# A change to a kernel

A Trainium2 kernel in Tile. Each change is traced through the code before it is run; then its result is given, and at the end why.

## The inputs

From the reference program:

~~~python
D_MODEL = 1024
BATCH = 1
SEQ = 128
DEPTH = 4
DEC_BATCH = 1
DEC_SEQ = 256
PAST_LEN = 128
GRID_W = 64
N_MIXERS = 4
HEAD_DIM = 64
ROPE_THETA = 10000.0
Q_BLOCK = 128
WINDOW = 128
EPS = 1e-6
NEG_INF = -1e30
A_HEADS = D_MODEL // (2 * HEAD_DIM)
A_VDIM = 2 * HEAD_DIM
GQA_HEADS = D_MODEL // HEAD_DIM
GQA_KV_HEADS = GQA_HEADS // 4
GQA_GROUP = GQA_HEADS // GQA_KV_HEADS
D_KDIM = 128
D_HEADS = D_MODEL // D_KDIM
D_VDIM = D_MODEL // D_HEADS
D_FDIM = D_HEADS * D_KDIM
CHUNK = 64
D_FF = -(-8 * D_MODEL // (3 * 256)) * 256
N_LAYERS_A = (DEPTH + 3) // 4
N_LAYERS_B = (DEPTH + 2) // 4
N_LAYERS_C = (DEPTH + 1) // 4
N_LAYERS_D = DEPTH // 4
kernel_name = 'hybrid_diffusion_prefix_trunk_step'
~~~

The reference program's inputs, by name, type and shape:

~~~text
x_prompt: float32 [1, 128, 1024]
x_sample: float32 [1, 256, 1024]
c: float32 [1, 1024]
cache_a_k: float32 [1, 1, 128, 16, 64]
cache_a_v: float32 [1, 1, 128, 8, 128]
cache_b_k: float32 [1, 1, 128, 4, 64]
cache_b_v: float32 [1, 1, 128, 4, 64]
cache_c_k: float32 [1, 1, 128, 4, 64]
cache_c_v: float32 [1, 1, 128, 4, 64]
state_d: float32 [1, 1, 2, 8, 128, 128]
c_ctx: float32 [1024]
norm_mix: float32 [4, 1024]
norm_ffn: float32 [4, 1024]
w_ada: float32 [4, 1024, 6144]
b_ada: float32 [4, 6144]
w_ffn_gate: float32 [4, 1024, 2816]
w_ffn_up: float32 [4, 1024, 2816]
w_ffn_down: float32 [4, 2816, 1024]
w_qkv_a: float32 [1, 1024, 3072]
w_o_a: float32 [1, 1024, 1024]
qn_a: float32 [1, 64]
kn_a: float32 [1, 64]
subln_a: float32 [1, 128]
lam_q1_a: float32 [1, 64]
lam_k1_a: float32 [1, 64]
lam_q2_a: float32 [1, 64]
lam_k2_a: float32 [1, 64]
w_qkv_b: float32 [1, 1024, 1536]
w_o_b: float32 [1, 1024, 1024]
qn_b: float32 [1, 64]
kn_b: float32 [1, 64]
sink_b: float32 [1, 16]
w_qkv_c: float32 [1, 1024, 1536]
w_o_c: float32 [1, 1024, 1024]
qn_c: float32 [1, 64]
kn_c: float32 [1, 64]
w_in_d: float32 [1, 1024, 5120]
w_o_d: float32 [1, 1024, 1024]
gn_d: float32 [1, 128]
lb_logits_d: float32 [2, 4, 1024]
~~~

## The kernel

This version passes the check below. Parts that the changes do not touch are left out, as marked.

~~~python
from contextlib import ExitStack, contextmanager, nullcontext
import numpy as np
import concourse.bass as bass
import concourse.tile as tile
from concourse import mybir
from concourse._compat import with_exitstack
F32 = mybir.dt.float32
F32R = mybir.dt.float32r
BF16 = mybir.dt.bfloat16
AF = mybir.ActivationFunctionType
ALU = mybir.AluOpType
AX = mybir.AxisListType
PSUM = bass.MemoryType.PSUM
D = 1024
KC = 8
TOK = 384
NP = 128
DFF = 2816
HALF = 11
EPS = 1e-6
UC = 1024
NX = TOK + 2
LOOKM = (3,3,3,4)
LOOKW = (3,4,4)
LOOKF = (4,4,4,4)
RAW_BUFS = 4
W_BUFS = 5
ADA_BUFS = 3
ADA_GROUPS = (1, 0, 2, 4, 3, 5)
SCALE_PE = (0, 1, 2)
PACE = ((0, 1, 2, 3),) * 3
LIM0 = 42
WARM = 16
DMAQ = "aawaawaacw"
PSCH = (4,4,5,5,5,6,6,7,7,7,8,8,9,9,9,10,10)
ILN = (0,0,0,0,0,1,1,2)
POPS = 2
IL0 = (0,0,0,0,0,0,1,0)
ADA_PE = ((4, 0), (4, 1), (4, 3), (4, 4), (4, 5), (4, 7), (3, 0), (3, 1), (3, 3), (3, 4), (3, 5), (3, 7))
ADA_QKV = ((0, 0, 1, 0, 0, 0, 1, 0),) * 4
ADA_A = (((0.5,1),),((0.5,1),),((1.6,2),),(),((0.5,1),),((1.6,2),))
HOLD = 7
ADA_PRIO = -100
HCOL = (0, 1024, 2048, 4096)
SPLIT_PRIO = -100
ADL = 2
FIN = ((1, 1.4), (1, 3.05), (2, 1.15), (2, 1.25), (2, 1.4), (2, 1.6))
EV = (4, 6)
# ... lines 49 to 55 stand in the diff
DBANKS = dict(acc=(4, 5, 1, 2, 3), tr=(7, 0, 6))
RMS_AT = 1
ATT_A = (2, 3, 1, 1, 2, 1, 0)
ATT_B = (3, 4, 2, 1, 1, 3, 0)
LN_EXP = "natural_log_exp_and_others"
SILU = "silu_and_others"
SIGM = "sigmoid_and_others"
def wo_first(li):
    return 5 if li == 3 else 4
def wo_order(li):
    n = wo_first(li)
    if li < 3:
        return [(k, d) for k in range(KC) for d in range(n)] + [(k, d) for d in range(n, 8) for k in range(KC)]
    last = KC - 1
    order = [(k, d) for k in range(last) for d in range(n)] + [(k, n) for k in range(last)]
    return order + [(last, d) for d in range(n + 1)] + [(k, d) for d in range(n + 1, 8) for k in range(KC)]
def hgrn_order():
    n = 8 - LATE
    seq = [(h, i) for h in range(n) for i in range(4)]
    return seq + [(h, i) for h in range(n, 8) for i in range(3)] + [(h, 3) for h in range(n, 8)]
def down_order():
    last = HALF - 1
    order = [(k, d) for d in (0, 1) for k in range(last)] + [(last, 0), (last, 1)]
    return order + [(k, d) for d in range(2, 8) for k in range(HALF)]
def slice_cols(li):
    if li == 0:
        return [0, 1536, 512, 2560]
    if li == 3:
        return [3072, 3584]
    return [0, 1024, 512]
def block_list():
    out = []
    for li in range(4):
        if li == 0:
            out += [("in", 0, k, c0, 512) for k in range(KC) for c0 in (2048, 1024)]
        if li == 3:
            out += [("in", li, k, c0, 128) for k in range(KC) for c0 in HCOL]
        for c0 in slice_cols(li):
            for k in range(KC):
                out.append(("in", li, k, c0, 512))
        if li == 3:
            for h, i in hgrn_order()[4:]:
                for k in range(KC):
                    out.append(("in", li, k, HCOL[i] + h * 128, 128))
        for k, d in wo_order(li):
            out.append(("o", li, k, d * 128, 128))
        for half in range(2):
            f0 = half * HALF
            rest = f0
            if half == 0:
                rest = f0 + 4
                for f in (f0, f0 + 2):
                    for k in range(KC):
                        for j in (f, f + 1):
                            out.append(("gate", li, k, j * 128, 128))
                            out.append(("up", li, k, j * 128, 128))
            for f in range(rest, f0 + HALF):
                for m in ("gate", "up"):
                    for k in range(KC):
                        out.append((m, li, k, f * 128, 128))
            for k, d in down_order():
                out.append(("down", li, f0 + k, d * 128, 128))
    return out
def ada_list():
    out = []
    for c in range(8):
        out += [(0, 0, c, True), (0, 1, c, c in SCALE_PE)]
    out += [(0, g, c, (g, c) in ADA_PE) for g in ADA_GROUPS[2:] for c in range(8)]
    return out + [(li, g, c, False) for li in (1, 2, 3) for g in ADA_GROUPS for c in range(8)]
@with_exitstack
def trunk(ctx: ExitStack, tc: tile.TileContext, a):
    nc = tc.nc
    V, S, G, T = nc.vector, nc.scalar, nc.gpsimd, nc.tensor
    const = ctx.enter_context(tc.tile_pool(name="const", bufs=1))
    big = ctx.enter_context(tc.tile_pool(name="big", bufs=1))
    wp = ctx.enter_context(tc.tile_pool(name="wp", bufs=W_BUFS))
    wk = ctx.enter_context(tc.tile_pool(name="wk", bufs=5))
    sm = ctx.enter_context(tc.tile_pool(name="sm", bufs=4))
    ada_ctx = ctx.enter_context(ExitStack())
    adap = ada_ctx.enter_context(tc.tile_pool(name="adap", bufs=1))
    pp = ctx.enter_context(tc.tile_pool(name="pp", bufs=1, space=PSUM))
# ... lines 137 to 149 left out
    def bank(kind="acc"):
# ... lines 151 to 153 left out
    def tbank():
        return bank("tr")
# ... lines 156 to 174 left out
    n_units = sum(b[4] for b in blocks) // UC
    st = dict(dma=0, split=0, blk=0, col=0, raw={}, hi={}, lo={}, look=3)
    def w_dma():
# ... lines 178 to 181 left out
        t = wp.tile([128, UC], F32, name="raw", tag="raw", bufs=RAW_BUFS)
# ... lines 183 to 191 left out
        S.copy(out=hi, in_=st["raw"][u])
# ... lines 193 to 219 left out
    def mod_tile(li):
        if li not in mods:
            mods[li] = sm.tile([128, 48, 2], F32, name="mod", tag="mod", bufs=2)
        return mods[li]
    dram = ctx.enter_context(tc.tile_pool(name="dram", bufs=1, space=bass.MemoryType.DRAM))
# ... lines 225 to 230 left out
        ad.update(pool=pool, cond=t, junk=pool.tile([128, UC], BF16, name="junk3"), load=192)
        while ada_dma():
            pass
    def ada_dma():
# ... lines 235 to 242 left out
        else:
            ad["held"] += 1
            t = ad["pool"].tile([128, D], F32, name="ada", tag="ada", bufs=ADA_BUFS)
# ... lines 246 to 248 left out
    def ada_finish(li, g):
        m = mod_of(li, g)
        V.tensor_tensor(out=m, in0=m, in1=bada[:, li, g * 8:g * 8 + 8].unsqueeze(2).to_broadcast([128, 8, 2]),
                        op=ALU.add)
        if g in (1, 4):
            V.scalar_tensor_tensor(out=m, in0=m, scalar=1.0,
                                   in1=norms[:, li, g // 4, :].unsqueeze(2).to_broadcast([128, 8, 2]),
                                   op0=ALU.add, op1=ALU.mult)
    def ada_parts():
# ... lines 258 to 268 left out
        def reduce(j):
            V.tensor_tensor_reduce(out=ad["junk"], in0=raw, in1=ad["cond"][:, j, :], op0=ALU.mult, op1=ALU.add,
# ... lines 271 to 273 left out
        def product():
            t = tbank()
            for k in range(KC):
                r = k % 4 * 32
                T.matmul(out=t[r:r + 32, 0:128], lhsT=condP[:, k, :], rhs=raw[:, k * 128:k * 128 + 128],
                         start=k < 4, stop=k >= 4)
            row = wk.tile([128, 128], F32, name="row", tag="row", bufs=1)
# ... lines 281 to 283 left out
        def turn(row):
            t = tbank()
            T.matmul(out=t[:, 0:2], lhsT=row, rhs=quarter, start=True, stop=True)
# ... lines 287 to 295 left out
    def ada_step(n=1):
        for _ in range(n):
# ... lines 298 to 301 left out
    def ada_until(li, g):
        end = max(i for i, e in enumerate(adas) if e[:2] == (li, g)) + 1
# ... lines 304 to 307 left out
    def rsqrt_parts(out, ss, scale, alloc):
# ... lines 309 to 312 left out
        def newton():
            V.tensor_scalar(out=v2, in0=ss, scalar1=-0.5 * scale, scalar2=-0.5 * EPS, op0=ALU.mult, op1=ALU.add)
            V.tensor_tensor(out=v2, in0=v2, in1=ln, op=ALU.mult)
            V.tensor_tensor(out=v2, in0=v2, in1=ln, op=ALU.mult)
            V.scalar_tensor_tensor(out=out, in0=v2, scalar=1.5, in1=ln, op0=ALU.add, op1=ALU.mult)
        return root, newton
    def rsqrt(out, ss, scale, shape, alloc):
        for part in rsqrt_parts(out, ss, scale, alloc):
            part()
    def mm3(out, lh, ll, rh, rl, start, stop):
        T.matmul(out=out, lhsT=lh, rhs=rh, start=start, stop=False)
        T.matmul(out=out, lhsT=lh, rhs=rl, start=False, stop=False)
        T.matmul(out=out, lhsT=ll, rhs=rh, start=False, stop=stop)
    nrm = {}
    def track(d):
        if d == 0:
            nrm["acc"] = wk.tile([128, TOK], F32, name="sqa", tag="sqa", bufs=1)
# ... lines 330 to 332 left out
        S.activation(out=sq, in_=x[:, d, :], func=AF.Square)
        V.tensor_tensor(out=nrm["acc"], in0=nrm["acc"], in1=sq, op=ALU.add)
    def x_update(d, ps, gate):
        for c0, c1, j in ((0, NP, 0), (NP, TOK, 1)):
            V.scalar_tensor_tensor(out=x[:, d, c0:c1], in0=ps[:, c0:c1], scalar=gate[:, d, j:j + 1],
                                   in1=x[:, d, c0:c1], op0=ALU.mult, op1=ALU.add)
    def pair(c, rows, lows):
# ... lines 340 to 343 left out
        row = rows[:, c % 2, :, :]
        n = 1 + (c in SCALE_PE)
        m = mod_tile(0)
        bank = [None]
# ... lines 348 to 351 left out
        def product():
            t = bank[0] = tbank()
            for g in range(n):
                for k in range(KC):
                    p = k % 4 * 32
                    T.matmul(out=t[p:p + 32, g * 128:g * 128 + 128], lhsT=condP[:, k, :],
                             rhs=raw[g][:, k * 128:k * 128 + 128], start=k < 4, stop=k >= 4)
            S.copy(out=row[:, 0:n, :], in_=t[:, 0:n * 128].rearrange("p (g n) -> p g n", g=n))
            if n == 1:
                for j in range(2):
                    V.tensor_tensor_reduce(out=junk, in0=raw[1], in1=condb[:, j, :], op0=ALU.mult, op1=ALU.add,
# ... lines 363 to 366 left out
        def turn():
            t = bank[0][:, 256:260]
            for g in range(n):
                T.matmul(out=t[:, 2 * g:2 * g + 2], lhsT=row[:, g, :], rhs=quarter, start=True, stop=True)
            V.tensor_copy(out=m[:, c:8 * n:8, :], in_=t[:, 0:2 * n].rearrange("p (g j) -> p g j", g=n))
            V.tensor_tensor(out=m[:, c:16:8, :], in0=m[:, c:16:8, :],
                            in1=bada[:, 0, c:16:8].unsqueeze(2).to_broadcast([128, 2, 2]), op=ALU.add)
            V.scalar_tensor_tensor(out=m[:, 8 + c, :], in0=m[:, 8 + c, :], scalar=1.0,
                                   in1=norms[:, 0, 0, c:c + 1].to_broadcast([128, 2]), op0=ALU.add, op1=ALU.mult)
        return product, turn
    def first_products(att, aside):
# ... lines 378 to 385 left out
        S.activation(out=condP[:, :, 0:2], in_=condT, func=AF.Silu)
        S.activation(out=crow, in_=crow, func=AF.Silu)
# ... lines 388 to 392 left out
        for _ in range(WARM):
            T.matmul(out=idle[:, 0:128], lhsT=ones, rhs=ones, start=True, stop=True)
        V.reduce_sum(out=quarter, in_=ident.rearrange("p (j i) -> p i j", i=32)[:, 0:2, :], axis=AX.X)
        ss = tbank()[:, :TOK]
        for c in range(KC):
            S.activation(out=sq[:, c, :], in_=x[:, c, :], func=AF.Square)
            if c % 2:
                V.tensor_tensor(out=sq[:, c, :], in0=sq[:, c - 1, :], in1=sq[:, c, :], op=ALU.add)
                T.matmul(out=ss, lhsT=ones, rhs=sq[:, c, :], start=c == 1, stop=c == KC - 1)
        r = wk.tile([128, TOK], F32, name="rn", tag="rn", bufs=1)
# ... lines 403 to 421 left out
        def products(k, i):
            wh, wl = take("in", 0, k, (2048, 1024)[i], 512, look=0 if k < KC - 1 else None)
            for p, (xs, ws) in enumerate(((hh, wh), (hh, wl), (hl, wh))):
                for t in range(3):
                    T.matmul(out=ps[3 * i + t], lhsT=xs[:, k, t * 128:t * 128 + 128], rhs=ws,
# ... lines 427 to 459 left out
    def modulated(c, r, sc, sh, hh, hl):
# ... lines 461 to 466 left out
        for c0, c1, j in ((0, NP, 0), (NP, TOK, 1)):
            ins = V.scalar_tensor_tensor(out=hl[:, c, c0:c1], in0=xr[:, c0:c1], scalar=sh[:, c, j:j + 1],
                                         in1=hh[:, c, c0:c1].bitcast(F32), op0=ALU.add, op1=ALU.subtract)
        if c == HOLD:
            hold["ada"] = ins.ins
    class Norm:
# ... lines 473 to 491 left out
        def rms(self):
            ss = tbank()[:, :TOK]
            T.matmul(out=ss, lhsT=ones, rhs=nrm["acc"], start=True, stop=True)
            self.r = wk.tile([128, TOK], F32, name="rn", tag="rn", bufs=1)
# ... lines 496 to 498 left out
        def scaled(self, ps):
            b = sm.tile([128, 2], F32, name="bx", tag="bx", bufs=8)
# ... lines 501 to 509 left out
    def proj_slices(li, hh, hl, cols, post, ids, step, pend=(), pops=1):
        pend = list(pend)
        for i, c0 in cols:
            ps = [bank_at(j) for j in ids[i]]
            for k in range(KC):
                step(i, k)
                for _ in range(pops):
# ... lines 517 to 519 left out
                for t in range(3):
                    c = slice(t * 128, t * 128 + 128)
                    T.matmul(out=ps[t], lhsT=hh[:, k, c], rhs=wh, start=k == 0, stop=False)
                    T.matmul(out=ps[t], lhsT=hh[:, k, c], rhs=wl, start=False, stop=False)
                for t in range(3):
                    c = slice(t * 128, t * 128 + 128)
                    T.matmul(out=ps[t], lhsT=hl[:, k, c], rhs=wh, start=False, stop=k == KC - 1)
# ... lines 527 to 531 left out
    def early(li, nd, ps, weights, hh, hl, step=0):
        todo = list(range(KC))
        for k in range(KC):
            for f, (wh, wl) in enumerate(weights(k)):
# ... lines 536 to 538 left out
            if k >= RMS_AT + 1:
                for _ in range(2):
# ... lines 541 to 543 left out
    def w_o(li, oh, ol, late):
# ... lines 545 to 551 left out
        for k, d in wo_order(li):
# ... lines 553 to 556 left out
            if d == n - 1 and k < KC:
                if k % 2:
                    ada_step(1)
                for _ in range(-(-len(late) // max(1, KC - 1 - k))):
# ... lines 561 to 570 left out
    def ffn(li, nd, pool):
        hh, hl = (pool.tile([128, KC, NX], F32R, name=n, tag=n) for n in ("fhh", "fhl"))
        gate = mod_of(li, 5)
        for half in range(2):
# ... lines 575 to 592 left out
            def evac_early(j, gp, up):
# ... lines 594 to 596 left out
                for c0, c1, j2 in ((0, NP, 0), (NP, TOK, 1)):
                    V.scalar_tensor_tensor(out=g[:, c0:c1], in0=u[:, c0:c1], scalar=bu[:, j2:j2 + 1],
                                           in1=g[:, c0:c1], op0=ALU.add, op1=ALU.mult)
# ... lines 600 to 613 left out
            for j in range(rest, HALF):
                ps = [bank() for _ in range(2)]
                for m, name in enumerate(("gate", "up")):
# ... lines 617 to 626 left out
            for k, d in down_order():
# ... lines 628 to 631 left out
                if k < HALF - 1:
                    continue
# ... lines 634 to 643 left out
    def attn_layer(li, att, nd):
# ... lines 645 to 663 left out
        def keys():
            return (big.tile([128, nkc, 512], F32, name="kT", tag="fh"),
                    big.tile([128, 4, vw], F32, name="vt", tag="fl"))
# ... lines 667 to 679 left out
        def load_caches():
            nc.sync.dma_start(out=kT[:, :, 0:128], in_=a["ck" + n])
            nc.sync.dma_start(out=vt[:, 0, :], in_=a["cv" + n])
        def prepare():
# ... lines 684 to 688 left out
            if diff:
                for i in range(2):
                    V.tensor_tensor_reduce(out=junk[:, 0:64], in0=lamv[:, 2 * i, :], in1=lamv[:, 2 * i + 1, :],
                                           op0=ALU.mult, op1=ALU.add, scale=1.0, scalar=0.0,
# ... lines 693 to 695 left out
                V.tensor_scalar(out=lam[:, 3:4], in0=lam[:, 2:3], scalar1=0.8 - 0.6, scalar2=-1.0,
                                op0=ALU.add, op1=ALU.mult)
                V.tensor_scalar(out=subg, in0=subg, scalar1=0.8, scalar2=None, op0=ALU.mult)
            if li == 1:
                V.tensor_copy(out=mk[:, 2, :], in_=ident)
                both = work()
                rest, part = both[:, 0:16], both[:, 16:32]
                V.tensor_copy(out=rest, in_=sink)
                for j in range(3):
                    V.tensor_copy(out=sink3, in_=rest)
                    if j == 0:
                        V.tensor_scalar(out=part, in0=sink3, scalar1=ident[:, 0:1], scalar2=None, op0=ALU.mult)
                    else:
                        V.scalar_tensor_tensor(out=part, in0=sink3, scalar=ident[:, j:j + 1], in1=part,
                                               op0=ALU.mult, op1=ALU.add)
                    V.tensor_tensor(out=rest, in0=rest, in1=sink3, op=ALU.subtract)
                V.tensor_copy(out=sink3, in_=part)
        def tiny():
            return sm.tile([128, 24], F32, name="tn", tag="tn", bufs=4)
        KPOS = (384, 128, 256)
        def post_norm(ps, which, col, nh, tchunk, copied=False):
# ... lines 717 to 722 left out
            def square(t):
                if t == 0:
                    xs["ss"] = sm.tile([128, 3, 8], F32, name="ss", tag="ss", bufs=2)
# ... lines 726 to 735 left out
            def norm():
                xs["r"] = sm.tile([128, 24], F32, name="rq", tag="rq", bufs=2)
# ... lines 738 to 747 left out
            def rot(t):
                def go():
# ... lines 750 to 767 left out
                    V.tensor_tensor(out=xh, in0=t1[:, :w], in1=t2[:, :w], op=ALU.add)
                return go
            def turn(t):
                def go():
                    tb = tbank()
                    nt = nh // 2
                    for j in range(nt):
                        T.transpose(tb[:, j * 128:j * 128 + 128], xs[t][:, j * 128:j * 128 + 128], ident)
# ... lines 776 to 792 left out
        def put_v(ps, c0, o, w):
            def go():
                for t in range(3):
                    S.copy(out=vt[:, VPOS[t], o:o + w], in_=ps[t][:, c0:c0 + w])
                nc.gpsimd.dma_start(out=a["v" + n][:, o:o + w], in_=vt[:, 3, o:o + w])
# ... lines 798 to 806 left out
        events, state, out, last = {}, {}, {}, [None]
        def at(e, rank, f, *args):
            events.setdefault(e, []).append((rank, len(events.get(e, [])), f, args))
        TORD = (1, 2, 0)
        def stats_of(c):
            if ("st", c) not in state:
                state["st", c] = sm.tile([128, 8, 6], F32, name="ast", tag="ast", bufs=3)
            return state["st", c]
        def scores(i, c, t):
# ... lines 816 to 818 left out
            maps = [bank("s") for _ in range(2)]
            for m, ps in enumerate(maps):
                lo = 64 * m
                T.matmul(out=ps[:, :nk], lhsT=qT[lo:lo + 64, c, t * 128:t * 128 + 128],
                         rhs=kT[lo:lo + 64, kc, k0:k0 + nk], start=True, stop=not masked)
            if masked:
                o = 256 if t == 1 else 128
                for ps in maps:
                    T.matmul(out=ps[:, o:o + 128], lhsT=mk[:, 2, :], rhs=mk[:, t - 1, :], start=False, stop=True)
            if li == 1:
                for m, ps in enumerate(maps):
                    hn = c // 4 * 8 + m * 4 + c % 4
                    T.matmul(out=ps[:, nk:nk + 1], lhsT=onesb, rhs=sink3[:, hn:hn + 1], start=True, stop=True)
            state["s", i] = [ps[:, :nk + (li == 1)] for ps in maps]
        def maxima(m, i, c, t):
            j, ps = 2 * t + m, state["s", i][m]
            V.tensor_reduce(out=stats_of(c)[:, 0, j:j + 1], in_=ps, op=ALU.max, axis=AX.X, negate=True)
        def exps(i, c, t):
            st_ = stats_of(c)
            state["p", i] = []
            for m, ps in enumerate(state.pop(("s", i))):
# ... lines 840 to 843 left out
                state["p", i].append(p[:, :w - (li == 1)])
        def inverse(i, c, t):
            j = slice(2 * t + int(diff), 2 * t + 2)
# ... lines 847 to 851 left out
        def combine(i, c, t):
            p = state["p", i]
            V.scalar_tensor_tensor(out=p[0], in0=p[1], scalar=stats_of(c)[:, 2, 2 * t:2 * t + 1], in1=p[0],
                                   op0=ALU.mult, op1=ALU.add)
        def divide(m, i, c, t):
            p, j = state["p", i][m], 2 * t + m
            last[0] = V.tensor_scalar(out=p, in0=p, scalar1=stats_of(c)[:, 2, j:j + 1], scalar2=None, op0=ALU.mult)
        def turn_p(i, c, t):
            p = state.pop(("p", i))
            w = 128 if t == 0 else TOK
            if diff:
                tb = tbank()
                for j in range(w // 128):
                    T.transpose(tb[:, j * 128:j * 128 + 128], p[0][:, j * 128:j * 128 + 128], ident)
                pt = att.tile([128, TOK], F32, name="pt", tag="pt", bufs=3)
                S.copy(out=pt[:, :w], in_=tb[:, :w])
                state["pt", i] = pt
                return
            if t == 0:
                tb = tbank()
                for m in range(2):
                    T.transpose(tb[:, m * 128:m * 128 + 128], p[m], ident)
                pt = att.tile([128, 256], F32, name="ptp", tag="ptp", bufs=2)
                S.copy(out=pt, in_=tb[:, :256])
                state["pt", i] = [pt[:, m * 128:m * 128 + 128] for m in range(2)]
                return
            if t == 1:
                state["pts", c] = [att.tile([128, 3, 256], F32, name="pts", tag="pts", bufs=2) for _ in range(2)]
            state["pt", i] = state["pts", c]
            for m in range(2):
                tb = tbank()
                for j in range(3):
                    T.transpose(tb[:, j * 128:j * 128 + 128], p[m][:, j * 128:j * 128 + 128], ident)
                S.copy(out=state["pts", c][m][:, :, (t - 1) * 128:t * 128],
                       in_=tb[:, :TOK].rearrange("p (k q) -> p k q", q=128))
        def pv(i, c, t):
            pt = state.pop(("pt", i))
            if ("o", c) not in state:
                state["o", c] = bank("o")
            o = state["o", c]
            if diff:
                kcs = (3,) if t == 0 else (0, 1, 2)
                for j, kc in enumerate(kcs):
                    T.matmul(out=o[:, t * 128:t * 128 + 128], lhsT=pt[:, j * 128:j * 128 + 128],
                             rhs=vt[:, kc, c * 128:c * 128 + 128], start=j == 0, stop=j == len(kcs) - 1)
# ... lines 897 to 899 left out
            for kc in (3,) if t == 0 else range(3):
                for m in range(2):
                    g = c // 4 * 2 + m
                    rows, vc = slice(m * 64, m * 64 + 64), slice(g * 64, g * 64 + 64)
                    if t == 0:
                        T.matmul(out=o[rows, 0:128], lhsT=vt[:, 3, vc], rhs=pt[m], start=True, stop=True)
                    else:
                        T.matmul(out=o[rows, 128:384], lhsT=vt[:, kc, vc], rhs=pt[m][:, kc, :],
                                 start=kc == 0, stop=kc == 2)
        def finish(c):
            o = state.pop(("o", c))[:, :TOK]
            st_ = state.pop(("st", c))
            if not diff:
                S.copy(out=out["oh"][:, c, :], in_=o)
                state["f", c] = o
                return
            osb = att.tile([128, TOK], F32, name="osb", tag="osb", bufs=2)
# ... lines 917 to 919 left out
            state["f", c] = o, st_, osb
        def finish_low(c):
            V.tensor_tensor(out=out["ol"][:, c, :], in0=state.pop(("f", c)), in1=out["oh"][:, c, :].bitcast(F32),
                            op=ALU.subtract)
        def finish_2(step, c):
            o, st_, osb = state["f", c]
# ... lines 926 to 929 left out
            elif step == 1:
                V.scalar_tensor_tensor(out=v, in0=ssq, scalar=1.0 / 128, in1=v, op0=ALU.mult, op1=ALU.add)
# ... lines 932 to 937 left out
            elif step == 4:
                V.scalar_tensor_tensor(out=y, in0=u, scalar=1.5, in1=y, op0=ALU.add, op1=ALU.mult)
            else:
# ... lines 941 to 943 left out
                state["osb", c] = osb
        def turn_o(c):
            oh, ol = out["oh"], out["ol"]
            osb = state.pop(("osb", c))
            tb = tbank()[:, :TOK]
            for t in range(3):
                T.transpose(tb[:, t * 128:t * 128 + 128], osb[:, t * 128:t * 128 + 128], ident)
# ... lines 951 to 968 left out
        for i, (c, t) in enumerate(items):
            args = (i, c, t)
            at(i, 0, scores, *args)
            if diff:
                at(i + 1, RK[0], inverse, *args)
                at(i, RK[1], maxima, 0, *args)
                at(i + 1, RK[2], coefficient, *args)
                at(i, RK[3], maxima, 1, *args)
                at(i + 1, RK[4], combine, *args)
                at(i, 3, exps, *args)
                for rank, what in ADA_A[i % len(ADA_A)]:
                    at(i, rank, fill, what)
                at(i + int(RK[6] < 0), abs(RK[6]), fill_end)
            else:
                at(i + 1, 1, maxima, 0, *args)
                at(i + 1, 1.1, maxima, 1, *args)
                at(i + 1, 3, exps, *args)
                at(i + cl, 3.1, inverse, *args)
                for m in range(2):
                    at(i + cl, 3.2, divide, m, *args)
            at(i + tl, r0 + 4, turn_p, *args)
            at(i + pl, r0 + 5, pv, *args)
            if i % 3 == 2:
                at(i + pl, r0 + 6, finish, c)
                if not diff:
                    at(i + pl + 1, 3.3, finish_low, c)
                if diff:
                    f = i + pl
                    for step_, (e, r) in enumerate(FIN):
                        at(f + e, r, finish_2, step_, c)
                    at(f + FIN[-1][0] + 1, r0 + 4.5, turn_o, c)
        place = [0]
        def advance():
            e = place[0]
            place[0] += 1
            for _, _, f, args in sorted(events.pop(e, []), key=lambda x: x[:2]):
                f(*args)
            return e
        if diff:
            banks(tr=(6, 7))
            with tc.manual_schedule(engines={mybir.EngineType.PE, mybir.EngineType.DVE}):
                hh, hl, ps = first_products(att, load_small)
            kT, vt = keys()
            qT = att.tile([128, KC, TOK], F32, name="qT", tag="qT")
            def step(i, k):
# ... lines 1014 to 1016 left out
                if i == 3:
                    for _ in range(IL0[k]):
# ... lines 1019 to 1024 left out
            pend = proj_slices(li, hh, hl, list(enumerate(slice_cols(li))), post, ids, step, pend)
        else:
            kT, vt = keys()
# ... lines 1028 to 1042 left out
            def turn_in():
                tm.extend(bank_at(i) for i in (3, 4, 5))
                for t in range(3):
                    for b in range(4):
                        T.transpose(tm[t][:, b * 128:b * 128 + 128], fm[b][:, t * 128:t * 128 + 128], ident)
            def step(i, k):
# ... lines 1049 to 1052 left out
                if i == 2:
                    for _ in range(ILN[k]):
# ... lines 1055 to 1062 left out
            pend = proj_slices(li, hh, hl, list(enumerate(rest, 1)), post, ids, step, pend, POPS)
# ... lines 1064 to 1070 left out
        for _ in range(n0):
            pend.pop(0)()
        with tc.manual_schedule(engines={mybir.EngineType.PE, mybir.EngineType.DVE}) if man else nullcontext():
            while place[0] < n_items + 1:
                i = advance()
                for _ in range(i % pend_at == 0 if diff else PSCH.count(i)):
# ... lines 1077 to 1086 left out
    def hgrn_layer(li, dp, nd):
        st["look"] = LOOKM[3]
        vt = dp.tile([128, 3, D], F32, name="vd", tag="vd")
        lbt = dp.tile([128, 2, 4, 8], F32, name="lbt", tag="lbt")
        nc.sync.dma_start(out=lbt, in_=a["lb"])
        rst = dp.tile([128, 2, TOK], F32, name="rst", tag="rst")
        nc.sync.dma_start(out=rst, in_=a["reset"])
        tri = dp.tile([128, 2, 64], F32, name="tri", tag="tri")
        nc.sync.dma_start(out=tri, in_=a["tri"])
        gn = dp.tile([128, 1], F32, name="gn", tag="gn")
        nc.sync.dma_start(out=gn, in_=a["gn"])
        attm = [dp.tile([128, 3, 128], F32, name=f"attm{d}", tag=f"attm{d}") for d in range(2)]
        for d in range(2):
            G.memset(attm[d], 0.0)
        mx = dp.tile([128, 2, 8], F32, name="mx", tag="mx")
        lb = dp.tile([128, 2, 8], F32, name="lbv", tag="lbv")
        oml = dp.tile([128, 2, 8], F32, name="oml", tag="oml")
        V.tensor_tensor(out=mx, in0=lbt[:, :, 0, :], in1=lbt[:, :, 1, :], op=ALU.max)
# ... lines 1105 to 1108 left out
        S.activation(out=lbt, in_=lbt, func=AF.Exp)
        V.tensor_tensor(out=mx, in0=lbt[:, :, 0, :], in1=lbt[:, :, 1, :], op=ALU.add)
        for i in (2, 3):
            V.tensor_tensor(out=mx, in0=mx, in1=lbt[:, :, i, :], op=ALU.add)
        V.reciprocal(out=mx, in_=mx)
        for i in range(4):
            V.tensor_tensor(out=lbt[:, :, i, :], in0=lbt[:, :, i, :], in1=mx, op=ALU.mult)
        V.tensor_tensor(out=lb, in0=lbt[:, :, 0, :], in1=lbt[:, :, 1, :], op=ALU.add)
        for i in (2, 3):
            V.tensor_tensor(out=lb, in0=lb, in1=lbt[:, :, i, :], op=ALU.add)
        V.tensor_tensor(out=lb, in0=lb, in1=lbt[:, :, 0, :], op=ALU.subtract)
        V.tensor_scalar(out=oml, in0=lb, scalar1=-1.0, scalar2=1.0, op0=ALU.mult, op1=ALU.add)
        def post(i, ps):
            def go(t):
                return lambda: S.copy(out=vt[:, t, i * 512:i * 512 + 512], in_=ps[t])
# ... lines 1124 to 1128 left out
        hs = {0: {i: nd.shifted(p) for i, p in enumerate(ps)}}
# ... lines 1130 to 1134 left out
        for f in proj_slices(li, hh, hl, list(enumerate(slice_cols(li))), post, ids, step):
# ... lines 1136 to 1139 left out
        def tiny():
            return sm.tile([128, 24], F32, name="tn", tag="tn", bufs=4)
        def tmp(tag, bufs):
            return dp.tile([128, TOK], F32, name=tag, tag=tag, bufs=bufs)
# ... lines 1144 to 1150 left out
        def gate_sig(h):
            gt = hs[h]["gt"] = tmp("gt", max(2, LATE))
# ... lines 1153 to 1155 left out
            V.scalar_tensor_tensor(out=gt, in0=hs[h][3], scalar=gn[:, 0:1], in1=gt, op0=ALU.mult, op1=ALU.mult)
        def last_gates():
            S.preload_act_table_set(SIGM)
            for h in range(8 - LATE, 8):
                gate_sig(h)
                gate_mul(h)
            S.preload_act_table_set(LN_EXP)
        def gates(h):
            q = hs[h]
            qp = q[0]
            qs = tmp("qs", 1)
            S.preload_act_table_set(SIGM)
            S.activation(out=qs, in_=qp, func=AF.Sigmoid)
            f = []
            for d in range(2):
                f.append(tmp(f"f{d}", 1))
                S.activation(out=f[d], in_=q[1 + d], func=AF.Sigmoid)
            if h < 8 - LATE:
                gate_sig(h)
            S.preload_act_table_set(LN_EXP)
            ks = []
            for d in range(2):
                V.tensor_scalar(out=f[d], in0=f[d], scalar1=oml[:, d, h:h + 1], scalar2=lb[:, d, h:h + 1],
                                op0=ALU.mult, op1=ALU.add)
                k = tmp(f"k{d}", 1)
                V.tensor_scalar(out=k, in0=f[d], scalar1=-1.0, scalar2=1.0, op0=ALU.mult, op1=ALU.add)
                ks.append(k)
                S.activation(out=f[d], in_=f[d], func=AF.Ln)
            V.tensor_tensor(out=qs, in0=qp, in1=qs, op=ALU.mult)
            if h < 8 - LATE:
                gate_mul(h)
            for d in range(2):
                cum, ec = tmp("cum", 1), tmp(f"qd{d}", 2)
                if d == 0:
                    V.tensor_tensor_scan(out=cum, data0=rst[:, 0, :], data1=f[d], initial=0.0,
                                         op0=ALU.mult, op1=ALU.add)
                else:
                    V.tensor_tensor_scan(out=cum[:, ::-1], data0=rst[:, 1, ::-1], data1=f[d][:, ::-1], initial=0.0,
                                         op0=ALU.mult, op1=ALU.add)
                e = 63 if d == 0 else 0
                c3 = cum.rearrange("p (c j) -> p c j", j=64)
                S.activation(out=ec, in_=cum, func=AF.Exp)
                V.tensor_tensor(out=f[d].rearrange("p (c j) -> p c j", j=64),
                                in0=c3[:, :, e:e + 1].to_broadcast([128, 6, 64]), in1=c3, op=ALU.subtract)
                S.activation(out=f[d], in_=f[d], func=AF.Exp)
                S.activation(out=cum, in_=cum, func=AF.Exp, scale=-1.0)
                dec = sm.tile([128, 6], F32, name="dec", tag="dec", bufs=4)
                V.tensor_copy(out=dec, in_=ec.rearrange("p (c j) -> p c j", j=64)[:, :, e])
                V.tensor_tensor(out=ec, in0=ec, in1=qs, op=ALU.mult)
                ko, ki = f[d], ks[d]
                V.tensor_tensor(out=ko, in0=f[d], in1=ks[d], op=ALU.mult)
                V.tensor_tensor(out=ki, in0=cum, in1=ks[d], op=ALU.mult)
                q["qd", d], q["ki", d], q["ko", d], q["dec", d] = ec, ki, ko, dec
            s0 = dp.tile([128, 2, 128], F32, name="s0", tag="s0", bufs=2)
            nc.gpsimd.dma_start(out=s0, in_=a["state"][h])
            q["s0"] = s0
        def rec_a(h):
            q = hs[h]
            at_ = tbank()
            for d in range(2):
                for t in range(3):
                    for c in range(2):
                        o = t * 128 + c * 64
                        T.matmul(out=at_[c * 64:c * 64 + 64, d * 192 + t * 64:d * 192 + t * 64 + 64],
                                 lhsT=q["ki", d][:, o:o + 64], rhs=q["qd", d][:, o:o + 64], start=True, stop=True)
            for d in range(2):
                for c in range(2):
                    r = slice(c * 64, c * 64 + 64)
                    V.tensor_tensor(out=attm[d][r, :, c * 64:c * 64 + 64],
                                    in0=at_[r, d * 192:d * 192 + 192].rearrange("p (t j) -> p t j", j=64),
                                    in1=tri[r, d, :].unsqueeze(1).to_broadcast([64, 3, 64]), op=ALU.mult)
                    if d:
                        V.tensor_tensor(out=attm[0][r, :, c * 64:c * 64 + 64], in0=attm[0][r, :, c * 64:c * 64 + 64],
                                        in1=attm[1][r, :, c * 64:c * 64 + 64], op=ALU.add)
            for d in range(2):
                tb = tbank()[:, :TOK]
                for t in range(3):
                    T.transpose(tb[:, t * 128:t * 128 + 128], q["ko", d][:, t * 128:t * 128 + 128], ident)
                kt = tmp(f"kt{d}", 1)
# ... lines 1235 to 1266 stand in the diff
            for t in range(3):
                T.matmul(out=o[:, t * 128:t * 128 + 128], lhsT=attm[0][:, t, :], rhs=vt[:, t, h * 128:h * 128 + 128],
                         start=t == 0, stop=False)
            todo = [[], []]
            for j in range(5):
                for d in range(2):
                    if j == 3:
                        c, s = ORD[d][4], q["sv"][:, d, 3, :]
                    elif j == 4:
                        c, s = (5 if d == 0 else 2), q["sv"][:, d, 2, :]
                    else:
                        c, s = ORD[d][j], q["s0"][:, d, :] if j == 0 else q["sv"][:, d, j - 1, :]
                    todo[c % 2].append((c, s, d))
            todo = [todo[i % 2][i // 2] for i in range(10)]
            for i, (c, s, d) in enumerate(todo):
                r = c % 2 * 64
                T.matmul(out=o[r:r + 64, c // 2 * 128:c // 2 * 128 + 128], lhsT=q["qd", d][:, c * 64:c * 64 + 64],
                         rhs=s, start=False, stop=i >= 8)
        def rec_d(h):
            q = hs[h]
            o = q["o"]
            ss, r = tiny(), tiny()
            sq = work()
            for t in range(3):
                S.activation(out=sq[:, t * 128:t * 128 + 128], in_=o[:, t * 128:t * 128 + 128], func=AF.Square,
                             accum_out=ss[:, t:t + 1])
            rsqrt(r[:, 0:3], ss[:, 0:3], 1.0 / 128, None, lambda: tiny()[:, 0:3])
            on = q["on"] = tmp("on", max(1, LATE))
            V.tensor_tensor(out=on.rearrange("p (t e) -> p t e", e=128),
                            in0=o[:, :TOK].rearrange("p (t e) -> p t e", e=128),
                            in1=r[:, 0:3].unsqueeze(2).to_broadcast([128, 3, 128]), op=ALU.mult)
        def rec_f(h):
            q = hs.pop(h)
            tb = tbank()[:, :TOK]
            for t in range(3):
                T.transpose(tb[:, t * 128:t * 128 + 128], q["on"][:, t * 128:t * 128 + 128], ident)
            r = q["on"]
            V.tensor_tensor(out=r, in0=tb, in1=q["gt"], op=ALU.mult)
            S.copy(out=oh[:, h, :], in_=r)
            V.tensor_tensor(out=ol[:, h, :], in0=r, in1=oh[:, h, :].bitcast(F32), op=ALU.subtract)
        seq = hgrn_order()
        slot = {x: n for n, x in enumerate(seq)}
        plan = {}
        def at(i, f):
            plan.setdefault(i, []).append(f)
        ready = [slot[h, 3 if h < 8 - LATE else 2] for h in range(8)]
# ... lines 1313 to 1323 stand in the diff
        for n, (h, i) in enumerate(seq):
            if h:
                proj(h, i)
            for f in plan.pop(n, []):
                f()
        late = []
        for i in sorted(plan):
            late += plan[i]
        return w_o(li, oh, ol, late)
    def body():
        nd = None
        for li in range(4):
            ad["limit"] = (LIM0, 144, 184, 184)[li]
            if li == 3:
                while ad["done"] < ad["load"]:
                    ada_step()
                ada_ctx.close()
            with ExitStack() as es:
                pool = es.enter_context(tc.tile_pool(name=f"mix{li}", bufs=1))
                nd = attn_layer(li, Att(pool), nd) if li < 3 else hgrn_layer(li, pool, nd)
            banks(acc=(2, 3, 4, 5, 0, 1) if li < 3 else (5, 1, 0, 2, 3, 4), tr=(6, 7))
            ad["limit"] = min((li + 2) * 48 - LIMF, ad["load"]) if li < 3 else 192
            st["look"] = LOOKF[li]
            with ExitStack() as es:
                if li == 3:
                    more_ada(es.enter_context(tc.tile_pool(name="ada3", bufs=1)))
                nd = ffn(li, nd, es.enter_context(tc.tile_pool(name=f"ffn{li}", bufs=1)))
    class Att:
        BUFS = dict(xh=3, p=7)
        def __init__(self, pool):
            self.pool = pool
        def tile(self, shape, dt, name, tag, bufs=None):
            return self.pool.tile(shape, dt, name=name, tag=tag, bufs=bufs or self.BUFS.get(tag, 1))
    cosin = const.tile([128, 2, 2, 64], F32, name="cosin")
    a0s = [big.tile([128, 4, D], F32, name="a0s", tag=tag) for tag in ("fh", "fl")]
    with tc.manual_schedule(engines={mybir.EngineType.Activation, mybir.EngineType.SP}):
        body()
def rope_constants():
    tok = np.arange(256)
    row, col = (tok // 64).astype(np.float32), (tok % 64).astype(np.float32)
    inv = (10000.0 ** (-np.arange(0, 32, 2, dtype=np.float32) / 32)).astype(np.float32)
    ang = np.stack([row[:, None] * inv, col[:, None] * inv], axis=1)
    cos, sin = np.cos(ang).astype(np.float32), np.sin(ang).astype(np.float32)
    c = np.stack([cos, cos], axis=2).reshape(256, 64)
    s = np.stack([-sin, sin], axis=2).reshape(256, 64)
    both = np.stack([c, s]).reshape(2, 2, 128, 64)
    return np.ascontiguousarray(both.transpose(2, 0, 1, 3)).reshape(128, 256)
def lay_out(inp):
    f = np.float32
    i = {k: np.asarray(v) for k, v in inp.items()}
    out = {}
    xc = np.concatenate([i["x_prompt"][0], i["x_sample"][0]], axis=0)
    out["x"] = xc.T.reshape(8, 128, 384).transpose(1, 0, 2)
    out["cond"] = np.stack([i["c_ctx"], i["c"][0]])
    out["bada"] = i["b_ada"].reshape(4, 48, 128).transpose(2, 0, 1)
    out["norms"] = np.stack([i["norm_mix"], i["norm_ffn"]], axis=1).reshape(4, 2, 8, 128).transpose(3, 0, 1, 2)
    out["ident"] = np.eye(128, dtype=f)
    heads = [h for j in range(8) for h in ((j // 4) * 8 + j % 4, (j // 4) * 8 + 4 + j % 4)]
    perm = np.concatenate([np.arange(h * 64, h * 64 + 64) for h in heads])
    win = [i["w_qkv_a"][0]]
    for m in ("b", "c"):
        w = i[f"w_qkv_{m}"][0]
        win.append(np.concatenate([w[:, :1024][:, perm], w[:, 1024:]], axis=1))
    win.append(i["w_in_d"][0])
    wo = [i[f"w_o_{m}"][0] for m in "abcd"]
    wo[1:3] = [w[perm] for w in wo[1:3]]
    mats = {"in": win, "o": wo, "gate": i["w_ffn_gate"], "up": i["w_ffn_up"], "down": i["w_ffn_down"]}
    blocks = block_list()
    total = sum(b[4] for b in blocks)
    pack = np.empty((total // UC, 128, UC), f)
    pos = 0
    for m, li, k, c0, w in blocks:
        u, o = divmod(pos, UC)
        pack[u, :, o:o + w] = mats[m][li][k * 128:(k + 1) * 128, c0:c0 + w]
        pos += w
    out["w"] = pack
    entries = ada_list()
    ada = np.empty((len(entries), 128, 1024), f)
    for n, (li, g, c, pe) in enumerate(entries):
        w = i["w_ada"][li][:, g * 1024 + c * 128:g * 1024 + c * 128 + 128]
        ada[n] = w.reshape(8, 128, 128).transpose(1, 0, 2).reshape(128, 1024) if pe else w.T
# ... lines 1405 to 1433 left out
    out["state"] = i["state_d"][0, 0].transpose(1, 2, 0, 3)
    return {k: np.ascontiguousarray(v) for k, v in out.items()}
OUTS = {
    "y": (128, 8, 384), "ka": (128, 1024), "va": (128, 1024), "kb": (128, 256), "vb": (128, 256),
    "kc": (128, 256), "vc": (128, 256), "new_d": (8, 128, 2, 128),
}
def kernel(**inputs):
# ... lines 1441 to 1456 left out
    y = np.ascontiguousarray(got["y"].transpose(1, 0, 2).reshape(1024, 384).T)
    return (
# ... lines 1459 to 1462 left out
        np.ascontiguousarray(got["new_d"].transpose(2, 0, 1, 3))[None, None],
    )
~~~

## The check

Each version is built for the chip and then run in the instruction-level simulator with its race detector on. The run must end, and the outputs must be finite and agree with the reference within bounds. A version can fail by a data race, a semaphore race, a deadlock, NaN or inf, wrong values, a read of memory that it has not written, or a refusal by the build. The simulator fills memory that was never written with NaN and refuses most reads of bytes that still belong to an earlier tile. Tile gives a tile its slot at its first write; tiles of one tag take their slots in the order in which the code first writes them, while other ready work may be reordered; a deadlock over slots is found when the kernel is built. The race detector takes semaphore waits and drains, with what follows from them, as order. Queue order serves between TensorE's matmuls and transposes, except in the row-tile case below; on another engine it does not order a compute instruction's write after an earlier compute instruction's read, whatever the distance. It also counts as data races, when nothing orders them, two engines on one PSUM bank and 32-partition quadrant, reads included; two matmuls from different row tiles of one tiling mode into one bank and quadrant; and two Pool instructions in which different Q7 cores both read or both write the same 16 partitions, the cores being counted from each operand's start partition. A wait on an engine's compute instruction covers its earlier compute instructions. Most reads of SBUF or PSUM bytes last written under another tensor's name are refused, padding included.

## Change 1, to the kernel above

~~~diff
--- before.py
+++ after.py
@@ -49,7 +49,7 @@
 GA = (1, 3, 5, 7)
 LIMF = 8
 LATE = 3
-RS = (0,1,2,4)
+RS = (1,2,4)
 N7 = 4
 PREP = 3
 RK = (1.0, 1.1, 1.2, 1.3, 1.5, 2.5, 5.5)
@@ -1235,32 +1235,32 @@
                 S.copy(out=kt, in_=tb)
                 q["kt", d] = kt
         ORD = ((2, 3, 4, 0, 1), (5, 4, 3, 1, 0))
-        def rec_b(h, d):
+        COUPLES = (((0, 2), (1, 5)), ((1, 4), (0, 3)), ((0, 4), (1, 3)), ((0, 0), (1, 1)), ((1, 0), (0, 1)))
+        def rec_b(h):
             q = hs[h]
-            if d == 0:
-                q["sv"] = dp.tile([128, 2, 5, 128], F32, name="sv", tag="sv", bufs=1)
-            sv = q["sv"]
-            bk = [tbank() for _ in range(2)]
+            sv = q["sv"] = dp.tile([128, 2, 5, 128], F32, name="sv", tag="sv", bufs=1)
+            bk = [tbank() for _ in range(3)]
+            homes = ((bk[2], bk[0], bk[0], bk[0], bk[0]), (bk[1], bk[1], bk[1], bk[1], bk[2]))
+            places = ((0, 0, 1, 2, 3), (0, 1, 2, 3, 1))
             at_ = {}
-            for c in ORD[d]:
-                used = sum(1 for cc in at_ if cc % 2 == c % 2)
-                out = at_[c] = bk[c % 2][:, used * 128:used * 128 + 128]
-                r = slice((c % 2) * 64, (c % 2) * 64 + 64)
-                t = c // 2
-                T.matmul(out=out, lhsT=q["kt", d][r, t * 128:t * 128 + 128], rhs=vt[r, t, h * 128:h * 128 + 128],
-                         start=True, stop=True)
-            prev = q["s0"][:, d, :]
-            for j in range(3):
-                c = ORD[d][j]
-                V.scalar_tensor_tensor(out=sv[:, d, j, :], in0=prev, scalar=q["dec", d][:, c:c + 1],
-                                       in1=at_[c], op0=ALU.mult, op1=ALU.add)
-                prev = sv[:, d, j, :]
-            V.tensor_copy(out=sv[:, d, 3, :], in_=at_[ORD[d][3]])
-            c = ORD[d][4]
-            V.scalar_tensor_tensor(out=sv[:, d, 4, :], in0=sv[:, d, 3, :], scalar=q["dec", d][:, c:c + 1],
-                                   in1=at_[c], op0=ALU.mult, op1=ALU.add)
-            if d:
-                nc.gpsimd.dma_start(out=a["new_d"][h], in_=sv[:, :, 4, :])
+            with tc.manual_schedule(engines={mybir.EngineType.PE}):
+                for n, couple in enumerate(COUPLES):
+                    for side, (d, c) in enumerate(couple):
+                        o = places[side][n] * 128
+                        out = at_[d, c] = homes[side][n][:, o:o + 128]
+                        r, t = slice(side * 64, side * 64 + 64), c // 2
+                        T.matmul(out=out, lhsT=q["kt", d][r, t * 128:t * 128 + 128],
+                                 rhs=vt[r, t, h * 128:h * 128 + 128], start=True, stop=True)
+            for j in range(5):
+                for d in range(2):
+                    c = ORD[d][j]
+                    if j == 3:
+                        V.tensor_copy(out=sv[:, d, 3, :], in_=at_[d, c])
+                        continue
+                    prev = q["s0"][:, d, :] if j == 0 else sv[:, d, j - 1, :]
+                    V.scalar_tensor_tensor(out=sv[:, d, j, :], in0=prev, scalar=q["dec", d][:, c:c + 1],
+                                           in1=at_[d, c], op0=ALU.mult, op1=ALU.add)
+            nc.gpsimd.dma_start(out=a["new_d"][h], in_=sv[:, :, 4, :])
         def rec_c(h):
             q = hs[h]
             o = q["o"] = tbank()
@@ -1313,11 +1313,10 @@
         for h in range(8):
             n = ready[h + 1] if h < 7 else ready[7] + N7
             at(n, lambda h=h: rec_a(h))
-            at(n + RS[0], lambda h=h: rec_b(h, 0))
-            at(n + RS[1], lambda h=h: rec_b(h, 1))
-            at(n + RS[2], lambda h=h: rec_c(h))
-            at(n + RS[2], lambda h=h: rec_d(h))
-            at(n + RS[3] if h < 8 - LATE else max(n + RS[3], len(seq)), lambda h=h: rec_f(h))
+            at(n + RS[0], lambda h=h: rec_b(h))
+            at(n + RS[1], lambda h=h: rec_c(h))
+            at(n + RS[1], lambda h=h: rec_d(h))
+            at(n + RS[2] if h < 8 - LATE else max(n + RS[2], len(seq)), lambda h=h: rec_f(h))
         for h in range(8):
             at(ready[h], lambda h=h: gates(h))
         at(slot[7, 3], last_gates)
~~~

### Trace

1. The hunks, in order.
- Hunk 1: `RS` drops from four entries to `(1,2,4)`.
- Hunk 2: `rec_b(h, d)` becomes `rec_b(h)`. It takes three `tbank()` banks instead of two and writes ten 128-column products into them by `COUPLES`, `homes` and `places`, inside `tc.manual_schedule` on PE. The row slice now comes from `side`. The recurrence into `sv` (tag `sv`, bufs=1) runs j outer, d inner. One DMA goes to `a["new_d"][h]`.
- Hunk 3: the plan calls `rec_b` once at `n + RS[0]`, `rec_c` and `rec_d` at `n + RS[1]`, `rec_f` at `n + RS[2]`.

2. Schedule indices. Old: `rec_b(h,0)` at n, `rec_b(h,1)` at n+1, `rec_c`/`rec_d` at n+2, `rec_f` at n+4. New: `rec_b` at n+1, `rec_c`/`rec_d` at n+2, `rec_f` at n+4. `RS[3]` is no longer used. Only the d=0 half moves, one slot later.

Is a single-buffered tile overwritten in program order before the moved read? `seq` has 32 entries and `ready` = 3, 7, 11, 15, 19, 22, 25, 28. So n = 7, 11, 15, 19, 22, 25, 28 for h = 0..6, and 32 for h = 7.
- `kt{d}` (bufs=1): written in `rec_a(h)` at n, read at n+1, next written at least three slots later.
- `dec` (bufs=4, two per head): `gates(h+1)` runs at n and `gates(h+2)` at n+3 or later, after `rec_b(h)` at n+1.
- `s0` (bufs=2): same pattern; its last reader `rec_c(h)` stays at n+2.
- `sv`: allocated at n+1, read by `rec_c` at n+2; the next head allocates at n+4 or later.

Every lifetime still closes before its slot is needed again.

3. Does `side` equal `c % 2`, and is every product made? Side 0 gets (0,2), (1,4), (0,4), (0,0), (1,0), all with even c, so rows 0:64. Side 1 gets (1,5), (0,3), (1,3), (1,1), (0,1), all odd, so rows 64:128. d=0 covers c = 2,3,4,0,1 = `ORD[0]`. d=1 covers c = 5,4,3,1,0 = `ORD[1]`. All ten keys of `at_` exist, with the same operands as before.

4. Destinations, in issue order:
- n=0: (0,2) → bk[2] 0:128, rows 0:64; (1,5) → bk[1] 0:128, rows 64:128
- n=1: (1,4) → bk[0] 0:128; (0,3) → bk[1] 128:256
- n=2: (0,4) → bk[0] 128:256; (1,3) → bk[1] 256:384
- n=3: (0,0) → bk[0] 256:384; (1,1) → bk[1] 384:512
- n=4: (1,0) → bk[0] 384:512, rows 0:64; (0,1) → bk[2] 128:256, rows 64:128

No column range is used twice, and the highest column is 512 fp32, one 2 KiB bank. Each matmul has `start=True, stop=True`. The Trainium skill's page PSUM — Partial Sum Buffer says such a matmul clears written-bits over the bank, not data, and overwrites its own outputs. Nothing accumulates, so earlier products in a bank survive.

5. The recurrence values. For j=0, `prev` is `s0[:, d, :]`; for j=1,2 it is `sv[:, d, j-1, :]`. j=3 copies `at_[d, ORD[d][3]]`. j=4 uses `sv[:, d, 3, :]` with `c = ORD[d][4]`. These are the old formulas. Each VectorE instruction has one PSUM tensor input, plus an SBUF input and a scalar that start at partition 0. The DMA reads `sv[:, :, 4, :]`, both halves written at j=4 just above it. GpSimd issues it from SBUF, and Tile places the wait. The arithmetic agrees with the passing version.

6. Are three transpose banks available? `DBANKS` lists `tr=(7, 0, 6)`, three banks. The body of `bank` and the call that installs `DBANKS` are left out, so rotation is not confirmed. With three banks in rotation, bk[0..2] occupy all of them.
- Earlier holders from `rec_a(h)` (`at_` and the two `tb`) are drained by reads issued at n.
- `o` of head h−1 was taken at (n−3)+2 at the latest and is read out by `rec_d` in that same slot.
- `rec_c(h)` next takes the bank after bk[2], whose readers in `rec_b` are already issued.

No printed line shows a reader placed after a write that needs its slot, so no cycle appears.

7. Which row tiles write each bank? `lhsT=q["kt", d][r, ...]` is 64 partitions by 128 columns. The Trainium skill's page TensorE: Matmul & The Clock Gate ties the row position to the operands' start partition. Side 0 is therefore the row tile at 0 and side 1 the row tile at 64, both in the same K=64, M=128 mode. Each output covers all 128 partitions, so all four quadrants.
- Old code: `bk[c % 2]` gave each row tile its own bank.
- New bk[0]: side 0 only. New bk[1]: side 1 only.
- New bk[2]: `homes[0][0]` from rows 0:64 (matmul 1) and `homes[1][4]` from rows 64:128 (matmul 10).

One PSUM tile now receives writes from two row tiles, on every head.

8. What orders matmul 1 before matmul 10? The check accepts queue order between TensorE instructions except across row tiles, and counts exactly this pair as a race. The PSUM page also says different row tiles may not use one bank together, that software must synchronise them, and that disjoint columns still collide. The eight matmuls in between are distance, not a wait. `manual_schedule` on PE keeps issue order, and no semaphore or drain is printed in the block. Tile gives two TensorE instructions on one tile queue order only.

9. Could a chain through another engine supply the order? PE would have to wait, between matmuls 1 and 10, on something that itself waited on matmul 1. The waits possible there are:
- `kt[1]`, from `S.copy` in `rec_a`;
- `vt`;
- the release of bk[1] and bk[0] by their previous tiles' readers.

All of these precede `rec_b` in program order and do not depend on matmul 1. The first reader of bk[2] is VectorE at j=0, d=0, reading `at_[0, 2]`. It is traced after all ten matmuls, so bank tracking makes it wait on the PE writes. It comes after both writes and cannot stand between them. The pair stays unordered.

10. Remaining places. VectorE reads of bk[0..2] follow all PE writes to those banks and are serialised by Tile per bank. ScalarE does not touch them. SBUF use is unchanged. `manual_schedule` with a PE set is already used in `attn_layer`, and here too it sits inside the Activation/SP block; its definition is not printed, so a refusal is unlikely but not excluded.

11. Weighing. Values, shapes, bounds and tile lifetimes close in steps 2 to 6. The one fault found is in steps 7 to 9: bk[2] is written from row tile 0 by (0,2) and from row tile 64 by (0,1) with no wait between. It arises on every schedule, first at `rec_b(0)` in slot 8 of layer 3. A build-time deadlock over the three `tr` banks would come earlier, but no printed line supports one. The forecast is a data race reported on PSUM bank bk[2].

Verdict before the run: it fails with a data race (chance of passing: 17 in 100).

### Result

The version failed with a data race.

~~~text
PsumBankConflict: PSUM bank conflict (core 0): PE WRITE(b6_14164) and the earlier PE WRITE(b6_14164) both use PSUM bank 1, partitions 0-31, and nothing orders them: the earlier instruction is PE instruction #7776 and engine PE is only synchronized with PE instructions through #7751. PSUM collision: two Tensor Engine matmuls from different row tiles (stationary operands at SBUF partitions 0 and 64, tiling mode 64x128) write the same PSUM bank quadrant (partitions 0-127 and 0-127) without ordering. The PE array runs different row tiles of one tiling mode concurrently; on trn2 this is NRT error 1004 (PSUM_COLLISION) at 4 or more fp32 columns per matmul and silently wrong sums at 1-2 columns.
Prior Instruction I-14167 :  PE Matmult wait:S[Activation_49]>=1206 out=[dt.float32@b6_14164_set:[[512, 128], [1, 128]]] in=[dt.float32@vd_13425_set+1024:[[3072, 64], [1, 128]], dt.float32@kt0_14076_set+128:[[384, 64], [1, 128]]] start_tensor_calc=True stop_tensor_calc=True tile_size=(64, 128) tile_position=(0, 0) 
Current Instruction I-14176 :  PE Matmult out=[dt.float32@b6_14164_set+128:[[512, 128], [1, 128]]] in=[dt.float32@vd_13425_set+196608:[[3072, 64], [1, 128]], dt.float32@kt0_14076_set+24576:[[384, 64], [1, 128]]] start_tensor_calc=True stop_tensor_calc=True tile_size=(64, 128) tile_position=(64, 0)  update:S[PE_49]+=2
~~~

## Trying a fix

Steps 7 to 9 found this fault. I-14167 is product `(0, 2)` at tile position (0, 0); I-14176 is `(0, 1)` at (64, 0), 128 columns further in `b6_14164`. PE #7776 lies beyond #7751. The repair must put an engine's read between them.

~~~diff
--- before.py
+++ after.py
@@ -1252,6 +1252,12 @@
                         T.matmul(out=out, lhsT=q["kt", d][r, t * 128:t * 128 + 128],
                                  rhs=vt[r, t, h * 128:h * 128 + 128], start=True, stop=True)
+                    if n == 0:
+                        V.scalar_tensor_tensor(out=sv[:, 0, 0, :], in0=q["s0"][:, 0, :],
+                                               scalar=q["dec", 0][:, 2:3], in1=at_[0, 2],
+                                               op0=ALU.mult, op1=ALU.add)
             for j in range(5):
                 for d in range(2):
+                    if j == 0 and d == 0:
+                        continue
                     c = ORD[d][j]
                     if j == 3:
~~~

VectorE now reads `at_[0, 2]` before `(0, 1)` is traced. That read waits for the first matmul, and Tile's same-bank tracking makes the last matmul wait for the read, so the row tiles are ordered. The formula and three banks stay. New risk: PE also depends on `s0` and the `sv` slot, but their producers and readers stand earlier, so no cycle appears. A fault hidden behind the first remains possible. Chance of passing: 87 in 100.

The patched version passed the check.

The pass confirms that the VectorE read of `at_[0, 2]` orders the two row tiles; the patched version was not run on a chip. It cures the fault and keeps three banks and one `rec_b`. It gives up the unbroken run of ten products: the last waits for VectorE. "The repair must put an engine's read between them" is too strong: by the rule, a bank for each row tile's overflow would also keep the two apart. That takes four banks, though, and `DBANKS` lists three `tr` banks; it was not tried.

## Why change 1 failed

The rule, from the message and the Trainium skill's page PSUM — Partial Sum Buffer: different row tiles of one tiling mode may not write one bank and quadrant unsynchronised, disjoint columns included. Before the change, `bk[c % 2]` gave each row tile its own PSUM tile.

On a chip an overlap would raise error 1004. Whether these two overlap with eight matmuls between them was not run.

The trace in hindsight. Step 7 decided it by listing the row tiles per bank; steps 8 and 9 showed no wait between matmuls 1 and 10. One detail of step 5 is false: the `tensor_copy` at j=3 has a PSUM input only, with no SBUF input and no scalar; nothing rests on it.

Step 6 rested on the unprinted `bank` and use of `DBANKS`, step 10 on the unprinted `manual_schedule`; both said so. The failing version built and ran to this pair, which settles both doubts for it: no slot deadlock, no refusal. The values of steps 3 to 5 were not compared in that run. The patched version keeps the same products and formulas, and its outputs agreed with the reference within the check's bounds.

To carry over. When matmuls from different row tiles of one tiling mode, such as K=64 matmuls from partitions 0 and 64, are repacked into PSUM banks, list for each PSUM tile the start partition of every `lhsT` that writes it. Two row tiles of one tiling mode in one bank and quadrant need a wait or an explicit drain between them; another engine's read of that bank, traced between them, can supply the wait; disjoint columns, issue order and distance do not.
